# A change to a kernel

A Trainium2 kernel in raw Bass. Each change is traced through the code before it is run; then its result is given, and at the end why.

## The inputs

From the reference program:

~~~python
D_MODEL = 1024
BATCH = 1
SEQ = 1024
DEPTH = 1
DEC_BATCH = 8
DEC_SEQ = 16
PAST_LEN = 128
CHUNK = 64
Q_BLOCK = 128
HEAD_DIM = 64
SB_HEADS = 8
FOX_HEADS = 8
SB_WIDTH = SB_HEADS * HEAD_DIM
FOX_WIDTH = FOX_HEADS * HEAD_DIM
IN_WIDTH = 3 * SB_WIDTH + 3 * FOX_WIDTH + FOX_HEADS
N_GROUPS = 4
EXPERTS_PER_GROUP = 4
N_EXPERTS = N_GROUPS * EXPERTS_PER_GROUP
TOP_K = 2
EXPERT_HIDDEN = 256
N_MOD = 6
RMS_EPS = 1e-6
kernel_name = 'stickbreak_fox_hmoe_stream_step'
_drawn_inputs = setup_inputs
def setup_inputs(seed: int = 0) -> dict:
    key = jax.random.key(seed)
    ks = jax.random.split(key, 32)
    f32 = jnp.float32
    def nrm(k, shape, scale):
        return jax.random.normal(k, shape, f32) * scale
    d = D_MODEL
    return {
        'x_prompt': nrm(ks[0], (BATCH, SEQ, d), 1.0),
        'x_sample': nrm(ks[1], (DEC_BATCH, DEC_SEQ, d), 1.0),
        'cache_sb_k': nrm(ks[2], (DEPTH, DEC_BATCH, SB_HEADS, PAST_LEN, HEAD_DIM), 1.0),
        'cache_sb_v': nrm(ks[3], (DEPTH, DEC_BATCH, SB_HEADS, PAST_LEN, HEAD_DIM), 1.0),
        'cache_fox_k': nrm(ks[4], (DEPTH, DEC_BATCH, FOX_HEADS, PAST_LEN, HEAD_DIM), 1.0),
        'cache_fox_v': nrm(ks[5], (DEPTH, DEC_BATCH, FOX_HEADS, PAST_LEN, HEAD_DIM), 1.0),
        'cache_fox_logf': jax.nn.log_sigmoid(2.0 + nrm(ks[6], (DEPTH, DEC_BATCH, FOX_HEADS, PAST_LEN), 1.0)),
        'c_prompt': nrm(ks[7], (BATCH, d), 1.0),
        'c_sample': nrm(ks[8], (DEC_BATCH, d), 1.0),
        'w_ada': nrm(ks[9], (DEPTH, d, N_MOD * d), d ** -0.5),
        'b_ada': nrm(ks[10], (DEPTH, N_MOD * d), 0.01),
        'g_mix': 1.0 + nrm(ks[11], (DEPTH, d), 0.02),
        'w_in': nrm(ks[12], (DEPTH, d, IN_WIDTH), d ** -0.5),
        'b_f': 2.0 + nrm(ks[13], (DEPTH, FOX_HEADS), 0.1),
        'w_ba': nrm(ks[14], (DEPTH, SB_WIDTH, d), SB_WIDTH ** -0.5),
        'w_bb': nrm(ks[15], (DEPTH, FOX_WIDTH, d), FOX_WIDTH ** -0.5),
        'w_gate': nrm(ks[16], (DEPTH, d, 2 * d), d ** -0.5),
        'b_gate': nrm(ks[17], (DEPTH, 2 * d), 0.01),
        'w_out': nrm(ks[18], (DEPTH, d, d), d ** -0.5),
        'g_moe': 1.0 + nrm(ks[19], (DEPTH, d), 0.02),
        'w_rg': nrm(ks[20], (DEPTH, d, N_GROUPS), d ** -0.5),
        'b_rg': nrm(ks[21], (DEPTH, N_GROUPS), 0.01),
        'w_re': nrm(ks[22], (DEPTH, d, N_EXPERTS), d ** -0.5),
        'b_re': nrm(ks[23], (DEPTH, N_EXPERTS), 0.01),
        'w1': nrm(ks[24], (DEPTH, N_EXPERTS, d, EXPERT_HIDDEN), d ** -0.5),
        'w3': nrm(ks[25], (DEPTH, N_EXPERTS, d, EXPERT_HIDDEN), d ** -0.5),
        'w2': nrm(ks[26], (DEPTH, N_EXPERTS, EXPERT_HIDDEN, d), EXPERT_HIDDEN ** -0.5),
        'g_final': 1.0 + nrm(ks[27], (d,), 0.02),
    }
def setup_inputs(seed=0):
    import zlib
    import numpy as np
    out = dict(_drawn_inputs(seed))
    spreads = {}
    factors = {'b_gate': 22.662,
     'b_rg': 55.438,
     'b_re': 60.634,
     'g_final': 30.141,
     'g_mix': 2.779,
     'cache_fox_logf': 2.843,
     'g_moe': 3.749}
    for name, (base, spread) in spreads.items():
        noise = np.random.default_rng([zlib.crc32(name.encode()), seed]).standard_normal(out[name].shape)
        drawn = base * np.exp(spread * noise) if base else spread * noise
        out[name] = __import__('jax').numpy.asarray(drawn.astype(out[name].dtype))
    for name, factor in factors.items():
        out[name] = (out[name] * factor).astype(out[name].dtype)
    return out
~~~

## The kernel

This version passes the check below. Parts that the changes do not touch are left out, as marked.

~~~python
import concourse.bass as bass
from concourse import mybir
from contextlib import ExitStack
F32 = mybir.dt.float32
F32R = mybir.dt.float32r
BF16 = mybir.dt.bfloat16
I32 = mybir.dt.int32
ACT = mybir.ActivationFunctionType
ALU = mybir.AluOpType
AX = mybir.AxisListType.X
P = 128
D = 1024
KD = D // P
SEQ = 1024
NB, NQ, PAST = 8, 16, 128
T = SEQ + NB * NQ
TT = T // P
CH = 384
NC = T // CH
HD, H = 64, 8
PAIRS = H // 2
PASTS = NB * PAST
SB_Q, SB_K, SB_V = 0, 512, 1024
FX_Q, FX_K, FX_V, FX_F = 1536, 2048, 2560, 3072
# ... lines 25 to 31 stand in the diff
    def __init__(self, sem, base=0):
        self.sem, self.base, self.n = sem, base, 0
    def inc(self, ins):
# ... lines 35 to 41 left out
def program(nc, x_prompt, x_sample, cache_sb_k, cache_sb_v, cache_fox_k, cache_fox_v, cache_fox_logf,
            c_prompt, c_sample, w_ada, b_ada, g_mix, w_in, b_f, w_ba, w_bb, w_gate, b_gate, w_out,
            g_moe, w_rg, b_rg, w_re, b_re, w1, w3, w2, g_final,
            y_prompt, y_sample, sbk_p, sbv_p, fxk_p, fxv_p, lf_p, sbk_s, sbv_s, fxk_s, fxv_s, lf_s):
    scratch = lambda name, shape, dt=F32: nc.dram_tensor(name, shape, dt, kind="Internal").ap()
    ada_d = scratch("ada_d", (6, NB + 1, D))
    qkhi_d = scratch("qkhi_d", (2 * KD, P, T))
    qklo_d = scratch("qklo_d", (2 * KD, P, T))
    kchi_d = scratch("kchi_d", (KD, P, PASTS))
    kclo_d = scratch("kclo_d", (KD, P, PASTS))
# ... lines 52 to 60 stand in the diff
        def give_back():
            nc.clear_and_free_semaphores(taken)
            nc.all_engine_barrier()
        def sem(name):
            taken.append(nc.alloc_semaphore(f"{stage}_{name}"))
            return taken[-1]
        if stage != "all":
            ctx.callback(give_back)
        sb = lambda name, shape, dt=F32: ctx.enter_context(nc.sbuf_tensor(f"{stage}_{name}", shape, dt))
        return sb, sem
    with top:
        sb, sem = holder(top, "all")
# ... lines 73 to 78 left out
        G = top.enter_context(nc.psum_tensor("G", [P, 6, 512], F32))
        TB = top.enter_context(nc.psum_tensor("TB", [P, 2, 512], F32))
        def stage_pre(hhi, hlo, both, wvhi, wvlo, z):
            ctx = ExitStack()
            with ctx:
# ... lines 84 to 89 left out
                raw = [sb(f"raw{j}", [P, 2, 512]) for j in range(4)]
                whi = [sb(f"whi{j}", [P, 2, 512], F32R) for j in range(3)]
                wlo = [sb(f"wlo{j}", [P, 2, 512], F32R) for j in range(2)]
# ... lines 93 to 100 left out
                ss = sb("ss", [P, TT])
# ... lines 102 to 110 left out
                squared, rooted, inverted, scaled, turned, x_act, x_dve, late_step, late_ready, done_act, done_dve, hi_ready, lo_ready = (
                    sem("squared"), sem("rooted"), sem("inverted"), sem("scaled"), sem("turned"), sem("x_act"), sem("x_dve"), sem("late_step"),
# ... lines 113 to 127 left out
                def _(sp):
                    def load(n):
                        if n >= 4:
                            old = n - 4
                            if old in at_v:
                                sp.wait_ge(v_lo, at_v.index(old) + 1)
                            else:
                                sp.wait_ge(w_lo, at_w.index(old) + 1)
                        if n in at_v:
                            c = at_v.index(n)
                            src = w_v[:, 2 * c:2 * c + 2, SB_V:SB_V + 512]
                        else:
                            c = at_w.index(n)
                            half, r = GROUPS[c // 4]
                            col = r * D + half * 512
                            src = w_ada_v[:, 2 * (c % 4):2 * (c % 4) + 2, col:col + 512]
                        sp.dma_start(raw[n % 4][:], src).then_inc(raw_in[n % 4], 16)
# ... lines 145 to 161 left out
                    sp.dma_start(fraw[:], w_v[:, :, FX_F:FX_F + H]).then_inc(f_in, 16)
# ... lines 163 to 313 left out
                def _(dve):
# ... lines 315 to 317 left out
                    def finish(n):
# ... lines 319 to 323 left out
                        col = lambda first: vec[:, first + 4 * half:first + 4 * half + 4].unsqueeze(2).to_broadcast(wide)
# ... lines 325 to 403 left out
        def stage_project(hhi, hlo, both, wvhi, wvlo, z, first_q, first_in, last_gate, last_out):
            ctx = ExitStack()
            with ctx:
                sb, sem = holder(ctx, "proj")
                right = lambda name, shape, dt=F32: ctx.enter_context(nc.sbuf_tensor(f"proj_{name}", shape, dt, side="right"))
                wraw = [right(f"wraw{j}", [P, KD, P]) for j in range(3)]
                whi = [right(f"whi{j}", [P, KD, P], F32R) for j in range(2)]
                wlo = [right(f"wlo{j}", [P, KD, P], F32R) for j in range(2)]
# ... lines 412 to 416 left out
                tok = [sb(f"tok{j}", [P, 3 * 512]) for j in range(2)]
# ... lines 418 to 428 left out
                o_out = [sem(f"o_out{j}") for j in range(2)]
# ... lines 430 to 451 left out
                def add_col(step, u):
# ... lines 453 to 455 left out
                    else:
                        col = {("q", 0): SB_Q, ("k", 0): SB_K, ("q", 1): FX_Q, ("k", 1): FX_K}[kind[0:2]] + kind[2] * P
# ... lines 458 to 498 left out
                def _(sp):
                    def load(c):
                        if c >= 3:
                            sp.wait_ge(w_lo, c - 2)
                        src, hi, _, _ = chunks[c]
                        dst = wraw[c % 3][:]
                        if len(hi.shape) == 2:
                            dst = wraw[c % 3][:].rearrange("p k n -> p (k n)").rearrange("p (k n) -> p k n", n=512)
                        sp.dma_start(dst, src).then_inc(w_in_[c % 3], 16)
# ... lines 508 to 575 left out
                    def load_bias(u):
# ... lines 577 to 583 left out
                        col = r * D + half * 512
# ... lines 585 to 738 left out
                def _(dve):
# ... lines 740 to 766 left out
                    for u in range(NU):
# ... lines 768 to 796 left out
                        elif kind[0] == "a":
# ... lines 798 to 805 left out
                            ins = dve.tensor_tensor(st[:, 0:512], G[LO:LO + NR, 3 * (u % 2), :], st[:, 0:512], ALU.add)
                            if r == 4:
                                step.then_wait(dve, ins)
                                ins = dve.scalar_tensor_tensor(st[:, 0:512], st[:, 0:512], 1.0, st[:, 1024:1536], ALU.add, ALU.mult)
                            ins.then_inc(ev_dve, 1)
        def stage_items(yhi, ylo, first_q, first_in, last_out, early):
            ctx = ExitStack()
            with ctx:
# ... lines 814 to 833 left out
                blank = sb("blank", [P, D])
                blank_out, early_in, early_split = sem("blank_out"), sem("early_in"), sem("early_split")
                raw0, hi0, lo0 = early
# ... lines 837 to 874 left out
                def _(pool):
                    step = Count(masks)
                    def past_only(m, f):
                        step.then_wait(pool, pool.affine_select(out=m[:], in_=m[:], compare_op=ALU.is_ge, fill=-MASKED if f else MASKED,
# ... lines 879 to 888 left out
                    for f in both:
# ... lines 890 to 892 left out
                        step.then_wait(pool, pool.affine_select(out=v, in_=v, compare_op=ALU.is_ge, fill=fill, base=0,
                                                                pattern=[[-NQ, NB], [0, NQ]], channel_multiplier=1))
                        step.then_wait(pool, pool.affine_select(out=v, in_=v, compare_op=ALU.is_ge, fill=fill, base=NQ - 1,
                                                                pattern=[[NQ, NB], [0, NQ]], channel_multiplier=-1))
                @block.sync
                def _(sp):
# ... lines 899 to 904 left out
                    def load_f(h):
                        row = fb[h % 2]
                        sp.dma_start(row[:, 0:SEQ], F_d[h:h + 1, 0:SEQ].to_broadcast([P, SEQ])).then_inc(f_in[h % 2], 16)
                        for b in range(NB):
                            sp.dma_start(row[b * NQ:(b + 1) * NQ, SEQ:SEQ + P],
                                         F_d[h:h + 1, SEQ + b * PAST:SEQ + (b + 1) * PAST].to_broadcast([NQ, PAST])).then_inc(f_in[h % 2], 16)
                        sp.dma_start(row[:, SEQ + P:SEQ + 2 * P], F_d[h:h + 1, SEQ + PASTS:SEQ + PASTS + P].to_broadcast([P, P])).then_inc(f_in[h % 2], 16)
                    for k, (f, h) in enumerate(heads):
# ... lines 913 to 924 left out
                        for half, csrc in enumerate((kchi_d, kclo_d)):
# ... lines 926 to 930 left out
                        if k % 2 == 0 and k:
                            if k >= 4:
                                sp.wait_ge(pv_done, n_pv[TT * (k - 2)])
# ... lines 934 to 947 stand in the diff
                        f, h, t = items[n]
                        g, side = slot(n), n // TT % 2
                        if n == TT - 1 or n == TT:
# ... lines 951 to 1026 left out
                def _(act):
# ... lines 1028 to 1038 left out
                    def exponent(n):
                        w, s = keys(n), n % (AHEAD + 1)
                        act.wait_ge(min_ready, n_fx[n + 1])
                        act.activation(S[s][:, 0:w], S[s][:, 0:w], ACT.Exp, bias=mx[:, s:s + 1], scale=-1.0,
                                       accum_out=ssum[:, s:s + 1]).then_inc(exp_ready, 1)
                    def take(n):
                        for c in range((nblocks(n) + 3) // 4):
                            x, nb = uses[n] + c, min(4, nblocks(n) - 4 * c)
                            if n >= 2:
                                act.wait_ge(pv_done, n_pv[n - 1])
                            act.wait_ge(turned, x + 1)
                            if late(n):
                                act.activation(W2[pair_of(*items[n][0:2]) % 2][:, :, items[n][1] % 2, :], TB[:, x % 2, 0:nb * P].rearrange("p (b n) -> p b n", n=P),
                                               ACT.Copy).then_inc(t_taken, 1)
                            else:
                                act.activation(WT[n % 2][:, 4 * c:4 * c + nb, :].rearrange("p b n -> p (b n)"), TB[:, x % 2, 0:nb * P],
                                               ACT.Copy).then_inc(t_taken, 1)
                    def high_y(n):
                        f, h, t = items[n]
                        act.wait_ge(pv_done, n_pv[n + 1])
                        for e in both if late(n) else (h % 2,):
                            a, t0, w = slice(e * HD, (e + 1) * HD), t // 4 * 4, (t % 4 + 1) * P
                            first = e * P if late(n) else 0
# ... lines 1062 to 1075 left out
                def _(dve):
# ... lines 1077 to 1114 left out
                    def low_y(n):
# ... lines 1116 to 1118 left out
                        for e in both if late(n) else (h % 2,):
                            a, t0, w = slice(e * HD, (e + 1) * HD), t // 4 * 4, (t % 4 + 1) * P
                            first = e * P if late(n) else 0
# ... lines 1122 to 1140 left out
        def stage_merge(yhi, ylo, mhi, mlo, oraw, early, q_place, owhi, owlo):
            ctx = ExitStack()
            with ctx:
                sb, sem = holder(ctx, "merge")
                E = 2
                SPLIT = 3
                wraw = [early[0][:, j] for j in range(E)] + [sb(f"mraw{j}", [P, 4, P])[:] for j in range(E, 4)]
                whi = [early[1][:, j] for j in range(E)] + [sb(f"mwhi{j}", [P, 4, P], F32R)[:] for j in range(E, 4)]
                wlo = [early[2][:, j] for j in range(E)] + [sb(f"mwlo{j}", [P, 4, P], F32R)[:] for j in range(E, 4)]
# ... lines 1150 to 1160 left out
                def _(sp):
# ... lines 1162 to 1174 left out
                    for c in range(4):
                        sp.dma_start(oraw[c][:], w_out[0].rearrange("(k p) n -> p k n", p=P)[:, 2 * c:2 * c + 2, 0:512]).then_inc(o_in, 16)
# ... lines 1177 to 1198 left out
                def _(act):
                    def high(n):
# ... lines 1201 to 1203 left out
                        act.activation(whi[n % 4], wraw[n % 4], ACT.Copy).then_inc(w_hi, 1)
                    def high_mix(i):
                        act.wait_ge(mix_ready, i + 1)
                        act.activation(mhi[:, i, :], sg[2 * i % 4][:], ACT.Copy).then_inc(mix_hi, 1)
                    for n in range(E, 4):
                        high(n)
                    for i in range(KD):
# ... lines 1211 to 1213 left out
                        if i == KD - 1:
                            act.wait_ge(prod_done, NU)
                            act.wait_ge(o_in, 64)
                            for c in range(SPLIT):
                                act.activation(owhi[:, 2 * c:2 * c + 2, 0:512], oraw[c][:], ACT.Copy).then_inc(o_hi, 1)
                        high_mix(i)
                @block.vector
                def _(dve):
                    def low(n):
# ... lines 1223 to 1225 left out
                        dve.tensor_tensor(wlo[n % 4], wraw[n % 4], whi[n % 4].bitcast(F32), ALU.subtract).then_inc(w_lo, 1)
                    def gate(n):
# ... lines 1228 to 1230 left out
                        dve.tensor_tensor(wide(sg[n % 4]), G[:, g:g + 3, 0:CH], wide(sg[n % 4]), ALU.mult).then_inc(m_ready, 1)
                    def low_mix(i):
                        dve.wait_ge(mix_hi, i + 1)
                        dve.tensor_tensor(mlo[:, i, :], sg[2 * i % 4][:], mhi[:, i, :].bitcast(F32), ALU.subtract).then_inc(mix_lo, 1)
# ... lines 1235 to 1242 left out
                    for c in range(SPLIT):
                        dve.wait_ge(o_hi, c + 1)
                        dve.tensor_tensor(owlo[:, 2 * c:2 * c + 2, 0:512], oraw[c][:], owhi[:, 2 * c:2 * c + 2, 0:512].bitcast(F32), ALU.subtract)
                    low_mix(KD - 1)
        class Values:
            def __init__(self, eng, table, top, first=None):
                self.eng, self.table, self.top, self.first, self.seen = eng, table, top, first, {}
            def __getitem__(self, n):
                if n == 0 and self.first is not None:
                    return self.first
                if n not in self.seen:
                    self.seen[n] = self.eng.value_load(self.table[0:1, n:n + 1], min_val=0, max_val=self.top)
# ... lines 1255 to 1275 stand in the diff
                self.ur = flat[:, 0:2 * KD * 2 * EH].rearrange("p (s k n) -> p s k n", s=2, n=2 * EH)
                self.dr = flat[:, 8 * D:12 * D].rearrange("p (s k n) -> p s k n", s=2, n=D)
                self.hg = [flat[:, (12 + j) * D:(13 + j) * D] for j in range(4)]
                self.taken = [nc.alloc_semaphore(f"first_{n}") for n in ("u00", "u01", "u10", "u11", "d0", "d1", "g0", "g1", "g2", "g3")]
# ... lines 1280 to 1282 left out
            def gather(self, pool, n, tok, h2_d):
                pool.indirect_dma_start(self.hg[n % 4], None, h2_d, bass.IndirectOffsetOnAxis(ap=tok[:, n:n + 1], axis=0)).then_inc(self.hg_in[n % 4], 16)
            def raw_up(self, side, c):
                return self.ur[:, bass.ds(side, 1), c * (KD // 2):(c + 1) * (KD // 2), :].rearrange("p a k n -> p (a k) n")
            def raw_down(self, side):
                return self.dr[:, bass.ds(side, 1)].rearrange("p a k n -> p (a k) n")
            def load_up(self, sp, n, c, expert, side, new):
                ks = slice(c * (KD // 2), (c + 1) * (KD // 2))
                for col, wv in ((0, self.w1v), (EH, self.w3v)):
                    sp.dma_start(self.ur[:, bass.ds(side, 1), ks, col:col + EH].rearrange("p a k n -> p (a k) n"),
                                 wv[:, bass.ds(expert, 1), ks].rearrange("p a k n -> p (a k) n"), cond=new).then_inc(self.u_in[n % 2][c], 16)
# ... lines 1294 to 1300 stand in the diff
                mod = sb("mod", [P, 3, D])
                NCOL = 6
                maps = mod[:].rearrange("p c n -> p (c n)").bitcast(BF16)
                at = maps[:, 0:2 * TT * P].rearrange("p (m n) -> p m n", n=P)
                to = maps[:, 2 * TT * P:2 * TT * (P + NCOL * SLOT_TILES)].rearrange("p (m c n) -> p m c n", c=NCOL, n=SLOT_TILES)
# ... lines 1306 to 1309 left out
                te2 = sb("te2", [P, SLOT_TILES])
                x1 = [sb(f"x1{j}", [P, D]) for j in range(3)]
                h2 = [sb(f"h2{j}", [P, D]) for j in range(2)]
                h2T = [sb(f"h2T{j}", [P, KD, P]) for j in range(2)]
                ss = sb("ss", [P, TT])
# ... lines 1315 to 1322 left out
                total = sb("total", [P, NE, TT])
# ... lines 1324 to 1336 left out
                te = sb("te", [P, SLOT_TILES])
# ... lines 1338 to 1345 left out
                w_hi, w_lo, prod_done, gated, x1_ready, squared, rooted, inverted, scaled, h2_ready = (
                    sem("w_hi"), sem("w_lo"), sem("prod_done"), sem("gated"), sem("x1_ready"), sem("squared"), sem("rooted"), sem("inverted"),
# ... lines 1348 to 1355 left out
                gate_done, gate_taken, gate_out = sem("gate_done"), sem("gate_taken"), sem("gate_out")
# ... lines 1357 to 1368 left out
                def _(sp):
                    def load_w(c):
                        sp.dma_start(raw_chunk(c), chunk(wv, c)).then_inc(w_in_[c % 4], 16)
                    def load_x(t):
# ... lines 1373 to 1375 left out
                        sp.dma_start(x1[t % 3][:], src).then_inc(x_in[t % 3], 16)
                    def load_mod(r, s):
                        dst = rows_of[r][s]
                        if s == 0:
                            sp.dma_start(dst, ada_d[r, 0:1, :].to_broadcast([P, D])).then_inc(mod_in[r, s], 16)
                        else:
                            for b in range(NB):
                                sp.dma_start(dst[b * NQ:(b + 1) * NQ, :], ada_d[r, b + 1:b + 2, :].to_broadcast([NQ, D])).then_inc(mod_in[r, s], 16)
# ... lines 1384 to 1393 left out
                    sp.dma_start(bias[:, 0:NG], b_rg.to_broadcast([P, NG])).then_inc(bias_in, 16)
                    sp.dma_start(bias[:, NG:NG + NE], b_re.to_broadcast([P, NE])).then_inc(bias_in, 16)
                    def load_gate():
                        sp.wait_ge(prod_done, TT)
                        wa_v = w_ada[0].rearrange("(k p) n -> p k n", p=P)
                        for c in range(4):
                            sp.dma_start(gate_w[:, 2 * c:2 * c + 2, :], wa_v[:, 2 * c:2 * c + 2, 5 * D:6 * D]).then_inc(gate_w_in[c], 16)
                        sp.dma_start(gate_b, b_ada[:, 5 * D:6 * D]).then_inc(gate_b_in, 16)
                    for t in range(TT):
# ... lines 1403 to 1405 left out
                        sp.dma_start(x1_d[t * P:(t + 1) * P, :], x1[t % 3][:]).then_inc(x1_out[t % 3], 16)
# ... lines 1407 to 1417 left out
                    sp.wait_ge(tiles_known, 1)
                    expert, side = Values(sp, tile_expert, NE - 1), Values(sp, tile_side, 1, 0)
                    first.load_up(sp, 0, 0, expert[0], side[0], None)
# ... lines 1421 to 1427 stand in the diff
                    step = Count(consts)
                    step.inc(pool.memset(tri[:], -1.0))
                    step.inc(pool.memset(zero16[:], 0.0))
# ... lines 1431 to 1434 left out
                    step.inc(pool.iota(jl[:], [[1, SLOT_TILES]], base=0, channel_multiplier=0, allow_small_or_imprecise_dtypes=True))
                    step.inc(pool.iota(cols[:], [[1, P]], base=0, channel_multiplier=0, allow_small_or_imprecise_dtypes=True))
                    step.inc(pool.iota(spare[:, 0:1], [[0, 1]], base=T, channel_multiplier=1, allow_small_or_imprecise_dtypes=True))
                    step.inc(pool.iota(spare[:, 1:2], [[0, 1]], base=-T, channel_multiplier=-1, allow_small_or_imprecise_dtypes=True))
# ... lines 1439 to 1464 left out
                def _(pe):
                    def out(t, halves=(0, 1)):
                        for half in halves:
                            if t >= 2:
                                pe.wait_ge(gated, t - 1)
# ... lines 1470 to 1491 left out
                    def gate(k):
                        if k == 0:
                            pe.wait_ge(gated, TT - 1)
# ... lines 1495 to 1534 left out
                def _(act):
# ... lines 1536 to 1546 left out
                    def take(t):
                        act.wait_ge(h2_turned, t + 1)
                        act.activation(h2T[t % 2][:], G[:, 4:6, :].rearrange("p c (k n) -> p (c k) n", n=P), ACT.Copy).then_inc(h2T_ready, 1)
# ... lines 1550 to 1565 left out
                def _(dve):
# ... lines 1567 to 1582 left out
                    def norm(t):
                        if t == 0 or t == TT - 1:
                            dve.wait_ge(mod_in[4, late(t)], 16 if t == 0 else 16 * NB)
                        dve.wait_ge(rooted, t + 1)
                        dve.reciprocal(ss[:, t:t + 1], ss[:, t:t + 1]).then_inc(inverted, 1)
                        dve.wait_ge(inverted, t + 1)
                        dve.scalar_tensor_tensor(h2[t % 2][:], x1[t % 3][:], ss[:, t:t + 1], rows_of[4][late(t)], ALU.mult, ALU.mult).then_inc(scaled, 1)
                        if t == TT - 1:
                            dve.wait_ge(mod_in[3, 1], 16 * NB)
                            dve.wait_ge(scaled, TT)
                            dve.wait_ge(h2_ready, TT - 1)
                            dve.tensor_tensor(h2[t % 2][:], h2[t % 2][:], rows_of[3][1], ALU.add).then_inc(h2_ready, 1)
# ... lines 1595 to 1600 left out
                    def do(ins):
                        step.then_wait(dve, ins)
# ... lines 1603 to 1637 left out
                    dve.tensor_tensor(weights[:, 1, :], weights[:, 0, :], m2[:], ALU.mult).then_inc(weights_known, 1)
# ... lines 1639 to 1677 left out
                    for c in range(3):
                        dve.tensor_tensor(to[:, :, 3 + c, :], to[:, :, 0, :], wp[:, c, :].unsqueeze(2).to_broadcast(m18), ALU.mult).then_inc(w_onehot, 1)
                    dve.wait_ge(counted, 1)
                    col = lambda bank, c: TB[:, bank, c * SLOT_TILES:(c + 1) * SLOT_TILES]
                    step.inc(dve.tensor_copy(te[:], col(0, 2)))
                    do(dve.tensor_scalar(te2[:], col(0, 0), spare[:, 1:2], spare[:, 0:1], ALU.mult, ALU.add))
                    dve.scalar_tensor_tensor(token, col(0, 1), float(P), te[:], ALU.mult, ALU.add).then_inc(tokens_known, 1)
                    do(dve.tensor_tensor(te2[:], te2[:], te[:], ALU.add))
                    step.inc(dve.scalar_tensor_tensor(dest, col(0, 1), float(P), te2[:], ALU.mult, ALU.add))
                    dve.wait_ge(shared, 1)
# ... lines 1688 to 1694 stand in the diff
                NT = SLOT_TILES
                HK = KD // 2
                hg, u_in, d_in, raw_up, raw_down = first.hg, first.u_in, first.d_in, first.raw_up, first.raw_down
# ... lines 1698 to 1701 left out
                dhi = [sb(f"dhi{j}", [P, 2, D], F32R) for j in range(2)]
                dlo = [sb(f"dlo{j}", [P, 2, D], F32R) for j in range(2)]
                sg = [sb(f"esg{j}", [P, EH]) for j in range(2)]
# ... lines 1705 to 1718 stand in the diff
                    return G[:, 2 + n % 2, :]
                def pieces(n):
                    return [slice(0, QK), slice(QK, HK)] if n == 0 else [slice(0, HK)]
# ... lines 1722 to 1724 left out
                def _(sp):
                    experts = Values(sp, tile_expert, NE - 1)
                    side = Values(sp, tile_side, 1, 0)
# ... lines 1728 to 1732 left out
                    def load_down(n):
                        sp.wait_ge(d_lo, n - 1)
                        first.load_down(sp, n, experts[n], side[n], other(n))
                    first.load_up(sp, 1, 0, experts[1], side[1], other(1))
                    first.load_up(sp, 1, 1, experts[1], side[1], other(1))
                    first.load_down(sp, 1, experts[1], side[1], other(1))
                    load_up(2, 0)
                    load_up(2, 1)
                    for n in range(NT + 2):
                        if 1 <= n < NT - 1:
                            load_down(n + 1)
# ... lines 1744 to 1771 stand in the diff
                    def turn_rows(n):
                        pe.wait_ge(hg_in[n % 4], 16 * (n // 4 + 1))
                        if n:
# ... lines 1775 to 1791 left out
                    def turn_act(n):
                        pe.wait_ge(a_ready, n + 1)
                        if n >= 2:
                            pe.wait_ge(a_lo, n - 1)
                        for k in range(2):
                            m = pe.transpose(TB[:, n % 2, k * P:(k + 1) * P], sg[n % 2][:, k * P:(k + 1) * P], ident[:])
                        m.then_inc(a_turned, 1)
                    def mm_down(n):
                        j = n % 2
# ... lines 1801 to 1808 stand in the diff
                                    m = pe.matmul(G[:, 4 + c, :], a[j][:, k, :], w[j][:, k, c * 512:(c + 1) * 512],
                                                  start=k == 0 and q == 0, stop=k == 1 and q == 2)
                            m.then_inc(down_done, 1)
                    turn_rows(0)
                    for n in range(NT + 1):
                        if n < NT:
                            mm_up(n)
                        if n + 1 < NT:
# ... lines 1817 to 1822 left out
                def _(act):
                    def high_up(n, c):
# ... lines 1825 to 1828 left out
                        for part in pieces(n):
                            act.activation(half(uhi[j], c)[:, part, :], raw_up(side[n], c)[:, part, :], ACT.Copy).then_inc(u_hi, 1)
                    def high_rows(n):
# ... lines 1832 to 1834 left out
                        act.activation(ghi[n % 2][:].rearrange("p (c k) n -> p c (k n)", c=2), turned_g, ACT.Copy).then_inc(g_hi, 1)
                    def gate(n):
                        act.wait_ge(up_done, n + 1)
                        if n >= 2:
                            act.wait_ge(a_turned, n - 1)
                        act.activation(sg[n % 2][:], up(n)[:, 0:EH], ACT.Sigmoid).then_inc(sg_ready, 1)
                    def high_down(n):
                        act.wait_ge(d_in[n % 2], 16 * (n // 2 + 1))
                        if n >= 2:
                            act.wait_ge(down_done, 2 * (n - 1))
                        act.activation(dhi[n % 2][:], raw_down(side[n]), ACT.Copy).then_inc(d_hi, 1)
                    def high_act(n):
                        act.wait_ge(a_turned, n + 1)
# ... lines 1848 to 1858 stand in the diff
                    high_up(0, 1)
# ... lines 1860 to 1867 stand in the diff
                            gate(n)
                        if n + 1 < NT:
                            high_rows(n + 1)
                            high_up(n + 1, 1)
                        if n < NT:
                            high_down(n)
                @block.vector
                def _(dve):
# ... lines 1876 to 1885 left out
                    def gate(n):
                        s = sg[n % 2]
                        dve.wait_ge(sg_ready, n + 1)
                        dve.tensor_tensor(s[:], up(n)[:, 0:EH], s[:], ALU.mult).then_inc(gated, 1)
                        dve.wait_ge(gated, n + 1)
                        dve.scalar_tensor_tensor(s[:], up(n)[:, EH:2 * EH], share[:, n:n + 1], s[:], ALU.mult, ALU.mult).then_inc(a_ready, 1)
# ... lines 1892 to 1895 left out
                    def low_act(n):
                        j = n % 2
                        dve.wait_ge(a_hi, n + 1)
# ... lines 1899 to 1908 stand in the diff
                    low_up(0, 1)
                    for n in range(NT + 2):
                        if 1 <= n <= NT:
                            low_act(n - 1)
                        if n >= 2:
                            take(n - 2)
                        if 1 <= n <= NT:
                            low_down(n - 1)
                        if n + 1 < NT:
                            low_up(n + 1, 0)
                        if n < NT:
                            gate(n)
                        if n + 1 < NT:
                            low_rows(n + 1)
                            low_up(n + 1, 1)
        def stage_final(last):
# ... lines 1925 to 1980 stand in the diff
            whi, wlo = wide[:, 0], wide[:, 1]
        with nc.sbuf_tensor("last_gate", [P, T], F32, side="right") as last_gate:
            pass
        with nc.sbuf_tensor("y_place", [P, 2, KD, T], F32R, side="right"), nc.sbuf_tensor("q0", [P, 2, T], F32R, side="right") as q0, \
                nc.sbuf_tensor("ks0", [P, T], F32R, side="right") as ks0:
            first_q = (q0, ks0)
        with nc.sbuf_tensor("both", [P, KD, LO + NB + 1], F32R) as both, nc.sbuf_tensor("zf", [H, T], F32) as zf:
            with nc.sbuf_tensor("hhi", [P, KD, T], F32R) as hhi, nc.sbuf_tensor("hlo", [P, KD, T], F32R) as hlo, \
                    nc.sbuf_tensor("wvhi", [P, KD, 512], F32R, side="right") as wvhi, nc.sbuf_tensor("wvlo", [P, KD, 512], F32R, side="right") as wvlo:
                stage_pre(hhi, hlo, both, wvhi, wvlo, zf)
# ... lines 1991 to 1996 stand in the diff
                nc.sbuf_tensor("q_place", [P, 3, T], F32R, side="right") as q_place, \
                nc.sbuf_tensor("early_raw", [P, 2, 4, P], F32, side="right") as early_raw, \
                nc.sbuf_tensor("early_hi", [P, 2, 4, P], F32R, side="right") as early_hi, \
                nc.sbuf_tensor("early_lo", [P, 2, 4, P], F32R, side="right") as early_lo:
            early = (early_raw, early_hi, early_lo)
            stage_items(yhi, ylo, first_q, first_in, last_out, early)
            nc.clear_and_free_semaphores([first_in, last_out])
            nc.all_engine_barrier()
            oraw = [mixed.enter_context(nc.sbuf_tensor(f"oraw{c}", [P, 2, 512], F32)) for c in range(4)]
            with nc.sbuf_tensor("spent", [P, (KD + 2) * D], F32) as spent:
                gate_w, gate_b, gate_row = spent[:, 0:KD * D].rearrange("p (k n) -> p k n", n=D), spent[0:1, KD * D:(KD + 1) * D], spent[0:NB + 1, (KD + 1) * D:]
            mhi = mixed.enter_context(nc.sbuf_tensor("mixhi", [P, KD, T], F32R))
            mlo = mixed.enter_context(nc.sbuf_tensor("mixlo", [P, KD, T], F32R))
            stage_merge(yhi, ylo, mhi, mlo, oraw, early, q_place, whi, wlo)
# ... lines 2011 to 2019 stand in the diff
_INS = ['x_prompt', 'x_sample', 'cache_sb_k', 'cache_sb_v', 'cache_fox_k', 'cache_fox_v', 'cache_fox_logf', 'c_prompt', 'c_sample',
        'w_ada', 'b_ada', 'g_mix', 'w_in', 'b_f', 'w_ba', 'w_bb', 'w_gate', 'b_gate', 'w_out', 'g_moe', 'w_rg', 'b_rg', 'w_re', 'b_re',
        'w1', 'w3', 'w2', 'g_final']
# ... lines 2023 to 2039 left out
~~~

## The check

Each version is built for the chip and then run in the instruction-level simulator with its race detector on. The run must end, and the outputs must be finite and agree with the reference within bounds. A version can fail by a data race, a semaphore race, a deadlock, NaN or inf, wrong values, a read of memory that it has not written, or a refusal by the build. The simulator fills memory that was never written with NaN and refuses most reads of bytes that still belong to an earlier tile.

## Change 1, to the kernel above

~~~diff
--- before.py
+++ after.py
@@ -25,7 +25,6 @@
 NG, EG, NE, EH = 4, 4, 16, 256
 SLOT_TILES = 33
 MASKED = -1.0e30
-EARLY = 1
 LO = 32
 EPS = 1e-6
 class Count:
@@ -52,9 +51,9 @@
     v_d = scratch("v_d", (T, D))
     F_d = scratch("F_d", (H, SEQ + PASTS + P))
     gate_d = scratch("gate_d", (2 * KD, P, T))
-    x1_d = scratch("x1_d", (T, D))
+    x1_d = scratch("x1_d", (T + P, D))
     h2_d = scratch("h2_d", (T, D))
-    moe_d = scratch("moe_d", (T + P, D))
+    grow_d = scratch("grow_d", (NB + 1, D))
     top = ExitStack()
     def holder(ctx, stage):
         taken = []
@@ -934,14 +933,8 @@
                             load_v(k // 2)
                         if k == 2:
                             sp.wait_ge(masks, FIRST_MASK)
-                        if 2 <= k < 2 + (TT + 1) // 2:
-                            for t in (2 * k - 4, 2 * k - 3):
-                                sp.dma_start(moe_d[t * P:(t + 1) * P, :], blank[:]).then_inc(blank_out, 16)
-                        if k == 2 * H - 3:
-                            for j, w in enumerate((w_ba, w_bb)):
-                                sp.dma_start(raw0[:, j], w[0].rearrange("(k p) n -> p k n", p=P)[:, :, 0:P]).then_inc(early_in, 16)
-                    sp.wait_ge(last_out, 16)
-                    sp.wait_ge(blank_out, 16 * (TT + 1))
+                            sp.dma_start(x1_d[T:T + P, :], blank[:]).then_inc(blank_out, 16)
+                    sp.wait_ge(blank_out, 16)
                 @block.tensor
                 def _(pe):
                     def scores(n):
@@ -1255,21 +1248,10 @@
                 return self.seen[n]
         class Last:
             def __init__(self):
-                self.x1 = [sb(f"x1_{j}", [P, D]) for j in range(EARLY)]
-                self.g2 = [sb(f"g2_{j}", [P, D]) for j in range(2)]
                 self.gf = sb("gf", [P, D])
-                self.x1_in = [sem(f"last_x1_in{j}") for j in range(EARLY)]
-                self.g2_in, self.gf_in = sem("last_g2_in"), sem("last_gf_in")
-            def load(self, sp, i):
-                if i < NB:
-                    sp.dma_start(self.g2[1][i * NQ:(i + 1) * NQ, :], ada_d[5, i + 1:i + 2, :].to_broadcast([NQ, D])).then_inc(self.g2_in, 16)
-                elif i == NB:
-                    sp.dma_start(self.g2[0][:], ada_d[5, 0:1, :].to_broadcast([P, D])).then_inc(self.g2_in, 16)
-                elif i == NB + 1:
-                    sp.dma_start(self.gf[:], g_final.rearrange("(a n) -> a n", a=1).to_broadcast([P, D])).then_inc(self.gf_in, 16)
-                elif i < NB + 2 + EARLY:
-                    t = i - NB - 2
-                    sp.dma_start(self.x1[t][:], x1_d[t * P:(t + 1) * P, :]).then_inc(self.x1_in[t], 16)
+                self.gf_in = sem("last_gf_in")
+            def load(self, sp):
+                sp.dma_start(self.gf[:], g_final.rearrange("(a n) -> a n", a=1).to_broadcast([P, D])).then_inc(self.gf_in, 16)
         class First:
             def __init__(self, plain):
                 flat = plain[:].rearrange("p a k n -> p (a k n)")
@@ -1294,7 +1276,7 @@
             def load_down(self, sp, n, expert, side, new):
                 sp.dma_start(self.raw_down(side), self.w2v[:, bass.ds(expert, 1)].rearrange("p a k n -> p (a k) n"), cond=new)\
                   .then_inc(self.d_in[n % 2], 16)
-        def stage_tail(mhi, mlo, gate_w, gate_b, gate_row, raw, tile_expert, tile_side, token, dest, share, whi, wlo, staged, first):
+        def stage_tail(mhi, mlo, gate_w, gate_b, gate_row, raw, tile_expert, tile_side, token, dest, share, grow, whi, wlo, staged, first):
             ctx = ExitStack()
             with ctx:
                 sb, sem = holder(ctx, "tail")
@@ -1421,7 +1403,7 @@
                     first.load_up(sp, 0, 1, expert[0], side[0], None)
                     first.load_down(sp, 0, expert[0], side[0], None)
                     sp.wait_ge(gate_taken, 1)
-                    sp.dma_start(ada_d[5], gate_row).then_inc(gate_out, 16)
+                    sp.dma_start(grow_d, gate_row).then_inc(gate_out, 16)
                     sp.wait_ge(gate_out, 16)
                 @block.gpsimd
                 def _(pool):
@@ -1688,7 +1670,12 @@
                     do(dve.tensor_copy(share, col(1, 2)))
                     do(dve.tensor_tensor(share, col(1, 1), share, ALU.add))
                     do(dve.tensor_tensor(share, col(1, 0), share, ALU.add))
-        def stage_experts(tile_expert, tile_side, tok, dest, share, first, last):
+                    do(dve.scalar_tensor_tensor(te2[:], col(0, 1), float(P), te[:], ALU.mult, ALU.add))
+                    do(dve.tensor_scalar(te[:], te2[:], float(SEQ), None, ALU.is_ge))
+                    for b in range(1, NB):
+                        do(dve.scalar_tensor_tensor(te[:], te2[:], float(SEQ + b * NQ), te[:], ALU.is_ge, ALU.add))
+                    do(dve.tensor_copy(grow, te[:]))
+        def stage_experts(tile_expert, tile_side, tok, dest, share, grow, first, last):
             ctx = ExitStack()
             with ctx:
                 sb, sem = holder(ctx, "experts")
@@ -1705,14 +1692,16 @@
                 ahi = [sb(f"ahi{j}", [P, 2, P], F32R) for j in range(2)]
                 alo = [sb(f"alo{j}", [P, 2, P], F32R) for j in range(2)]
                 yo = [sb(f"yo{j}", [P, D]) for j in range(2)]
+                gr = [sb(f"gr{j}", [P, D]) for j in range(2)]
+                gr_in = [sem(f"gr_in{j}") for j in range(2)]
                 hg_in = first.hg_in
                 QK = KD // 4
                 splits = lambda n, c: 2 * n + c + 1 + (2 if n else c + 1)
                 y_out = sem("ey_out")
                 names = ("g_turned", "g_hi", "g_lo", "u_hi", "u_lo", "d_hi", "d_lo", "up_done", "sg_ready", "gated", "a_ready",
-                         "a_turned", "a_hi", "a_lo", "down_done", "y_act", "y_dve")
+                         "a_turned", "a_hi", "a_lo", "down_done", "y_gated")
                 (g_turned, g_hi, g_lo, u_hi, u_lo, d_hi, d_lo, up_done, sg_ready, gated, a_ready,
-                 a_turned, a_hi, a_lo, down_done, y_act, y_dve) = [sem("e_" + n) for n in names]
+                 a_turned, a_hi, a_lo, down_done, y_gated) = [sem("e_" + n) for n in names]
                 block = ctx.enter_context(nc.Block())
                 turned_g = G[:, 0:2, :]
                 def up(n):
@@ -1744,28 +1733,36 @@
                         if n + 3 < NT:
                             load_up(n + 3, 0)
                             load_up(n + 3, 1)
-                        if n >= 16:
-                            last.load(sp, n - 16)
+                        if n == 16:
+                            last.load(sp)
                 @block.gpsimd
                 def _(pool):
                     def gather(n):
                         if n >= 4:
                             pool.wait_ge(g_turned, n - 3)
                         first.gather(pool, n, tok, h2_d)
+                    def gather_gate(n):
+                        if n >= 2:
+                            pool.wait_ge(y_gated, 2 * n - 2)
+                        pool.indirect_dma_start(gr[n % 2][:], None, grow_d, bass.IndirectOffsetOnAxis(ap=grow[:, n:n + 1], axis=0))\
+                            .then_inc(gr_in[n % 2], 16)
                     def add_rows(n):
-                        pool.wait_ge(y_act, n + 1)
-                        pool.wait_ge(y_dve, n + 1)
+                        pool.wait_ge(y_gated, 2 * n + 2)
                         if n:
                             pool.wait_ge(y_out, 16 * n)
-                        pool.indirect_dma_start(moe_d, bass.IndirectOffsetOnAxis(ap=dest[:, n:n + 1], axis=0), yo[n % 2][:], None,
+                        pool.indirect_dma_start(x1_d, bass.IndirectOffsetOnAxis(ap=dest[:, n:n + 1], axis=0), yo[n % 2][:], None,
                                                 compute_op=ALU.add).then_inc(y_out, 16)
                     gather(2)
                     gather(3)
+                    gather_gate(0)
+                    gather_gate(1)
                     for n in range(NT + 2):
                         if n + 4 < NT:
                             gather(n + 4)
                         if n >= 2:
                             add_rows(n - 2)
+                            if n < NT:
+                                gather_gate(n)
                     pool.wait_ge(y_out, 16 * NT)
                 @block.tensor
                 def _(pe):
@@ -1801,8 +1798,7 @@
                         pe.wait_ge(a_lo, n + 1)
                         pe.wait_ge(d_lo, n + 1)
                         if n:
-                            pe.wait_ge(y_act, n)
-                            pe.wait_ge(y_dve, n)
+                            pe.wait_ge(y_gated, 2 * n)
                         for c in range(2):
                             for k in range(2):
                                 for q, (a, w) in enumerate(((ahi, dhi), (ahi, dlo), (alo, dhi))):
@@ -1848,11 +1844,6 @@
                         if n >= 2:
                             act.wait_ge(down_done, 2 * (n - 1))
                         act.activation(ahi[n % 2][:].rearrange("p k n -> p (k n)"), TB[:, n % 2, 0:EH], ACT.Copy).then_inc(a_hi, 1)
-                    def take(n):
-                        act.wait_ge(down_done, 2 * n + 1)
-                        if n >= 2:
-                            act.wait_ge(y_out, 16 * (n - 1))
-                        act.activation(yo[n % 2][:, 0:512], G[:, 4, :], ACT.Copy).then_inc(y_act, 1)
                     side = Values(act, tile_side, 1, 0)
                     high_up(0, 0)
                     high_rows(0)
@@ -1860,8 +1851,6 @@
                     for n in range(NT + 2):
                         if 1 <= n <= NT:
                             high_act(n - 1)
-                        if n >= 2:
-                            take(n - 2)
                         if n + 1 < NT:
                             high_up(n + 1, 0)
                         if n < NT:
@@ -1899,10 +1888,13 @@
                         dve.tensor_tensor(alo[j][:].rearrange("p k n -> p (k n)"), TB[:, j, 0:EH],
                                           ahi[j][:].bitcast(F32).rearrange("p k n -> p (k n)"), ALU.subtract).then_inc(a_lo, 1)
                     def take(n):
-                        dve.wait_ge(down_done, 2 * n + 2)
+                        dve.wait_ge(gr_in[n % 2], 16 * (n // 2 + 1))
                         if n >= 2:
                             dve.wait_ge(y_out, 16 * (n - 1))
-                        dve.tensor_copy(yo[n % 2][:, 512:1024], G[:, 5, :]).then_inc(y_dve, 1)
+                        for c in range(2):
+                            dve.wait_ge(down_done, 2 * n + 1 + c)
+                            dve.tensor_tensor(yo[n % 2][:, c * 512:(c + 1) * 512], G[:, 4 + c, :], gr[n % 2][:, c * 512:(c + 1) * 512],
+                                              ALU.mult).then_inc(y_gated, 1)
                     side = Values(dve, tile_side, 1, 0)
                     low_up(0, 0)
                     low_rows(0)
@@ -1925,56 +1917,37 @@
             ctx = ExitStack()
             with ctx:
                 sb, sem = holder(ctx, "final")
-                y = [sb(f"y{t}", [P, D]) for t in range(TT)]
-                x1 = last.x1 + [sb(f"x1{t}", [P, D]) for t in range(EARLY, TT)]
-                g2, gf, g2_in, gf_in = last.g2, last.gf, last.g2_in, last.gf_in
+                x2 = [sb(f"x2{t}", [P, D]) for t in range(TT)]
+                gf, gf_in = last.gf, last.gf_in
                 sqd = sb("sqd", [P, D])
                 ss = sb("ss", [P, TT])
-                y_in = [sem(f"y_in{t}") for t in range(TT)]
-                x1_in = last.x1_in + [sem(f"x1_in{t}") for t in range(EARLY, TT)]
-                gated, x2_ready, squared, rooted, inverted, o_ready, o_out = (
-                    sem("gated"), sem("x2_ready"), sem("squared"), sem("rooted"), sem("inverted"), sem("o_ready"), sem("o_out"))
+                x2_in = [sem(f"x2_in{t}") for t in range(TT)]
+                squared, rooted, inverted, o_ready, o_out = sem("squared"), sem("rooted"), sem("inverted"), sem("o_ready"), sem("o_out")
                 block = ctx.enter_context(nc.Block())
                 @block.sync
                 def _(sp):
                     for t in range(TT):
-                        sp.dma_start(y[t][:], moe_d[t * P:(t + 1) * P, :]).then_inc(y_in[t], 16)
-                        if t >= EARLY:
-                            sp.dma_start(x1[t][:], x1_d[t * P:(t + 1) * P, :]).then_inc(x1_in[t], 16)
+                        sp.dma_start(x2[t][:], x1_d[t * P:(t + 1) * P, :]).then_inc(x2_in[t], 16)
                     for t in range(TT):
                         sp.wait_ge(o_ready, t + 1)
                         dst = y_prompt[0, t * P:(t + 1) * P, :] if t < TT - 1 else y_sample.rearrange("b i n -> (b i) n")
-                        sp.dma_start(dst, x1[t][:]).then_inc(o_out, 16)
+                        sp.dma_start(dst, x2[t][:]).then_inc(o_out, 16)
                     sp.wait_ge(o_out, 16 * TT)
                 @block.scalar
                 def _(act):
                     for t in range(TT):
-                        act.wait_ge(x2_ready, t + 1)
-                        act.activation(sqd[:], x1[t][:], ACT.Square, accum_out=ss[:, t:t + 1]).then_inc(squared, 1)
+                        act.wait_ge(x2_in[t], 16)
+                        act.activation(sqd[:], x2[t][:], ACT.Square, accum_out=ss[:, t:t + 1]).then_inc(squared, 1)
                         act.wait_ge(squared, t + 1)
                         act.activation(ss[:, t:t + 1], ss[:, t:t + 1], ACT.Sqrt, bias=eps[:, 0:1], scale=1.0 / D).then_inc(rooted, 1)
                 @block.vector
                 def _(dve):
-                    def total(t):
-                        if t == 0:
-                            dve.wait_ge(g2_in, 16 * (1 + NB))
-                        dve.wait_ge(y_in[t], 16)
-                        dve.tensor_tensor(y[t][:], y[t][:], g2[t // (TT - 1)][:], ALU.mult).then_inc(gated, 1)
-                        dve.wait_ge(x1_in[t], 16)
-                        dve.wait_ge(gated, t + 1)
-                        dve.tensor_tensor(x1[t][:], x1[t][:], y[t][:], ALU.add).then_inc(x2_ready, 1)
-                    def norm(t):
-                        if t == 0:
-                            dve.wait_ge(gf_in, 16)
+                    dve.wait_ge(gf_in, 16)
+                    for t in range(TT):
                         dve.wait_ge(rooted, t + 1)
                         dve.reciprocal(ss[:, t:t + 1], ss[:, t:t + 1]).then_inc(inverted, 1)
                         dve.wait_ge(inverted, t + 1)
-                        dve.scalar_tensor_tensor(x1[t][:], x1[t][:], ss[:, t:t + 1], gf[:], ALU.mult, ALU.mult).then_inc(o_ready, 1)
-                    for t in range(TT + 1):
-                        if t < TT:
-                            total(t)
-                        if t >= 1:
-                            norm(t - 1)
+                        dve.scalar_tensor_tensor(x2[t][:], x2[t][:], ss[:, t:t + 1], gf[:], ALU.mult, ALU.mult).then_inc(o_ready, 1)
         mixed = ExitStack()
         first_in, last_out = nc.alloc_semaphore("first_in"), nc.alloc_semaphore("last_out")
         with nc.sbuf_tensor("wide", [P, 2, KD, D], F32R, side="right") as wide:
@@ -1991,6 +1964,7 @@
                 stage_project(hhi, hlo, both, wvhi, wvlo, zf, first_q, first_in, last_gate, last_out)
         tile_expert = sb("tile_expert", [P, SLOT_TILES], I32)
         tile_side = sb("tile_side", [P, SLOT_TILES], I32)
+        grow = sb("grow", [P, SLOT_TILES], I32)[:]
         token, dest = (slots[:, j * SLOT_TILES:(j + 1) * SLOT_TILES].bitcast(I32) for j in range(2))
         share = slots[:, 2 * SLOT_TILES:3 * SLOT_TILES]
         with nc.sbuf_tensor("yhi", [P, KD, T], F32R, side="right") as yhi, nc.sbuf_tensor("ylo", [P, KD, T], F32R, side="right") as ylo, \
@@ -2011,9 +1985,9 @@
         with nc.sbuf_tensor("plain", [P, 2, KD, D], F32, side="right") as plain:
             first = First(plain)
             with mixed:
-                stage_tail(mhi, mlo, gate_w, gate_b, gate_row, oraw, tile_expert, tile_side, token, dest, share, whi, wlo, plain[:, 1], first)
+                stage_tail(mhi, mlo, gate_w, gate_b, gate_row, oraw, tile_expert, tile_side, token, dest, share, grow, whi, wlo, plain[:, 1], first)
             last = Last()
-            stage_experts(tile_expert, tile_side, token, dest, share, first, last)
+            stage_experts(tile_expert, tile_side, token, dest, share, grow, first, last)
             nc.clear_and_free_semaphores(first.taken)
             nc.all_engine_barrier()
         stage_final(last)
~~~

### Trace

1. The diff, hunk by hunk.
- The constant `EARLY` goes.
- `x1_d` grows to (T + P, D), `moe_d` goes, and `grow_d` (9, D) is new.
- In `stage_items`' sync block, the nine blanking DMAs to `moe_d`, the two DMAs of `w_ba`/`w_bb` into `raw0` with their `early_in` increments, and `sp.wait_ge(last_out, 16)` go. One DMA of `blank` to `x1_d[T:T + P]` and `sp.wait_ge(blank_out, 16)` come in.
- `Last` keeps only `gf` and `gf_in`.
- `stage_tail` stores `gate_row` to `grow_d` and computes a new index table `grow`.
- `stage_experts` gains `gr0/1`, `gr_in0/1` and `y_gated`. `y_act`, `y_dve` and ScalarE's `take` go. The scatter accumulates into `x1_d`.
- `stage_final` loads `x2` and drops the gating and the add.
- At top level `grow` is [P, 33] I32, and the calls are extended.

2. The `stage_items` hunk, blanking part. `T` = 1152. Rows 1152 to 1279 of `x1_d` receive `blank` at k = 2, one increment of 16, and the wait asks for 16. Does the DMA read `blank` after its memset? It stands directly under `sp.wait_ge(masks, FIRST_MASK)`, the same wait that preceded the old k = 2 blanking. The Pool lines that set `blank` are left out. The count matches.

3. The `stage_items` hunk, early weights. The old lines at `k == 2 * H - 3` = 13 issue two DMAs, for j = 0 and 1, into `raw0[:, j]`, giving `early_in` a total of 32. After the change neither line exists. Who still needs them? The declarations `blank_out, early_in, early_split = sem(...)` and `raw0, hi0, lo0 = early` stay, and no other hunk touches `stage_items`.

4. The consumer side. `stage_merge` takes `early[0][:, j]`, `early[1][:, j]` and `early[2][:, j]` for j in range(E) with E = 2 as raw, high and low weights. Its ScalarE splits only `for n in range(E, 4): high(n)`, that is n = 2 and 3 at the start. So chunks 0 and 1 of `whi`/`wlo` must have been split inside `stage_items`, from `raw0`, into `hi0` and `lo0`, with `early_split` ordering the two halves. Those split lines are in the parts left out and are unchanged.

5. Could that split run without waiting on `early_in`? `raw0` is filled by a DMA, and the Trainium skill (DMA: Bandwidth & Descriptors) states that the completion semaphore is the only ordering an author has for a DMA's data. The earlier version passed with a race detector, so a wait for `early_in` to reach 32 likely precedes the high split. Might another loader of `raw0` exist? The passing version would then load it twice, and the printed pair j = 0, 1 covers exactly both halves of `early_raw`. After the change nothing printed raises `early_in` from 0. The split's engine therefore stops at its wait, and the block's end is never met by that engine. This follows to a hang in `stage_items`. Were the wait absent, the split would read `early_raw` that nobody loaded.

6. `last_out`. The removed SP wait was at the end of the block, before `nc.clear_and_free_semaphores([first_in, last_out])`. Does another wait cover the store of `last_gate`? `y_place` is reserved after `last_gate` is released, so the `yhi` region lies over it; writers of `yhi` would need their own ordering, in lines left out. With no wait that covers the store, the clear would be unordered with the store's increment. This stays undecided and comes after the hang.

7. `stage_tail`, `grow`. `te2` is rewritten after `dest` read it through `step.inc`; VectorE is in order and the intervening `do` calls wait on the running count. Row values: token 1023 gives 0. Token 1024 gives `is_ge` 1024 = 1 with no more terms, so 1. Token 1151: 1 plus b = 1..7 (thresholds 1040 to 1136), so 8. `grow_d` has rows 0 to 8, so all are in bounds. `te` is read by the `token` instruction before it is rewritten, and the intervening `do` calls wait on the running count. The PSUM operand is only `col(0, 1)`, so one PSUM tensor per instruction.

8. `grow_d` is stored with `gate_out` waited to 16 before the stage ends, and the gathers come a stage later. The unused slots' `dest`, T + p, fits the 1280 rows of `x1_d`.

9. `stage_experts`. `gather_gate(0)` and `(1)` fill both `gr`. Trip n = 2: `add_rows(0)` waits `y_gated` >= 2, then `gather_gate(2)` waits 2 * 2 - 2 = 2, which means take(0) is complete, so `gr[0]` is free. n = 32 waits for 62, which is take(30) done. The last is `add_rows(32)`, waiting for 66 = 2 * 33.
`take(n)` on VectorE waits `gr_in[n % 2]` 16 * (n // 2 + 1): n = 2 asks 32, the second gather on slot 0. The next gather on a slot is issued only after its previous take, so one is in flight per semaphore.
`yo[n % 2]` waits `y_out` 16 * (n - 1), so add n - 2 has landed.

10. Banks. `mm_down(n)` rewrites G[4] and G[5] after `y_gated` 2n, both takes of n - 1. `take` reads G[4] after `down_done` 2n + 1 and G[5] after 2n + 2. No same-bank overlap follows. Could take stall the chain? For n = 2 it needs add_rows(0), whose own wait needs only take(0). No cycle.

11. Scatters into `x1_d` are serialised by `y_out`, each waiting 16 * n, and Pool ends on 16 * 33. `gf` is loaded once at n == 16 and `gf_in` asks for 16. In `stage_final`, `x2` is loaded before Square under `x2_in`, and the VectorE chain waits `rooted` t + 1. These hold.

12. Weighing. The gated accumulation appears sound. The one thing removed without a replacement is the load that feeds `raw0` and `early_in`, while `E = 2` still makes the merge rely on the early split. The engine doing that split would wait on a semaphore that nothing raises, on every schedule and before the possible `last_out` clear problem. The forecast is a deadlock in `stage_items`. The remaining doubt is that the waiting lines themselves are not printed.

Verdict before the run: it deadlocks (chance of passing: 4 in 100).

### Result

The version deadlocked.

~~~text
DeadlockException: Deadlock detected!
simulate(): machine quiescent with 18 timeline(s) still parked — deadlock:
  Core 0: ACT is stuck at I-9166 (Activation, kernel.py:1067): items_early_in (Sem103) is 0 and must be >= 32. Nothing found on this core adds to it under that name.
  Core 0: SP is stuck at I-10413 (EventSemaphore, just after kernel.py:910): barrier_Pool_Activation_PE_DVE_SP_release (Sem97) is 0 and must be >= 1. PL I-10416 (EventSemaphore, just before kernel.py:61) would add 4, but comes 1 instruction after I-10415, where PL is stuck; 11 more instructions would add to it.
  Core 0: DVE is stuck at I-10276 (Reciprocal, kernel.p
~~~

## Trying a fix

Steps 3 to 5 found it: ACT's I-9166 waits for items_early_in >= 32, and the two deleted 16-increment loads were its only printed source. SP merely waits at its barrier (Sem97); DVE's line is cut. The same hunk dropped the last_out wait, likely needed before the clear (step 6).

~~~diff
--- before.py
+++ after.py
@@ -935,4 +935,8 @@
                             sp.wait_ge(masks, FIRST_MASK)
                             sp.dma_start(x1_d[T:T + P, :], blank[:]).then_inc(blank_out, 16)
+                        if k == 2 * H - 3:
+                            for j, w in enumerate((w_ba, w_bb)):
+                                sp.dma_start(raw0[:, j], w[0].rearrange("(k p) n -> p k n", p=P)[:, :, 0:P]).then_inc(early_in, 16)
+                    sp.wait_ge(last_out, 16)
                     sp.wait_ge(blank_out, 16)
                 @block.tensor
~~~

At k = 13 the two loads raise early_in to 32, so ACT's split gets both halves of raw0. The last_out wait places the store's completion before the semaphore is cleared. Both stood in the passing kernel, so neither adds space or a new count. What remains is the gated accumulation, which this run never reached: the grow indices, the gr and y_gated counts, and x1_d's earlier stores. They recount soundly, though some lines are left out. Chance of passing: 88 in 100.

The patched version passed the check.

The pass confirms that the two loads end the stop at `early_in` and that the gated accumulation agrees in the simulator; the patched version was not run on a chip. The patch cures the fault and keeps the change's purpose, giving up only two deletions. The need for `sp.wait_ge(last_out, 16)` stays unproven: no run tested it alone, and that part rests on left-out lines, as its "likely" admits.

## Why change 1 failed

The deciding rule comes from the code and the message: a wait needs increments that reach its value. The Trainium skill, in Debugging Trainium Hangs, lists an unsatisfiable semaphore wait as a cause of hangs. Before the change, the branch `if k == 2 * H - 3` supplied both the increments and the weight data. A chip would hang too (not run).

The trace in hindsight. Steps 3 to 5 decided it. Two steps contain a false statement. Step 1 says "the nine blanking DMAs to `moe_d`"; k runs 2 to 6 with two each, so there were ten, matching `16 * (TT + 1)` = 160. Step 12 calls the load "the one thing removed without a replacement", but the same hunk also removes `sp.wait_ge(last_out, 16)` and puts nothing in its place, as step 1 lists. The wait on `early_in` was inferred from left-out lines, and the message confirms it. Step 6's doubt over `last_out` also rested on left-out lines. The failing run does not settle it, and the patched version has that wait back, so the doubt does not apply there. The passing run agrees with steps 7 to 11 on the gated accumulation in the simulator.

To carry over. When a change deletes DMAs, list each semaphore they increment and each buffer they fill, and check whether the same stage (here the wait on `items_early_in`) or a later one (here through `E = 2`) still consumes them.
